# A change to a kernel

A Trainium2 kernel in raw Bass. Each change is traced through the code before it is run; then its result is given, and at the end why.

## The inputs

From the reference program:

~~~python
D_MODEL = 1024
BATCH = 1
SEQ = 512
DEPTH = 1
DEC_BATCH = 1
DEC_SEQ = 32
PAST_LEN = 256
CHUNK = 64
N_META = 16
D_CONV = D_MODEL
CONV_K = 31
N_HEADS = 16
HEAD_DIM = D_MODEL // N_HEADS
D_ATTN = N_HEADS * HEAD_DIM
D_FF = 4 * D_MODEL
Q_BLOCK = 128
EPS = 1e-6
ATTN_SCALE = HEAD_DIM ** -0.5
OFF_Q = 2 * D_CONV
OFF_K = OFF_Q + D_ATTN
OFF_V = OFF_K + D_ATTN
OFF_G = OFF_V + D_ATTN
D_IN = OFF_G + 2 * D_MODEL
kernel_name = "stickbreak_conformer_hybrid_step"
_drawn_inputs = setup_inputs
def setup_inputs(seed: int = 0) -> dict:
    key = jax.random.key(seed)
    ks = jax.random.split(key, 20)
    nrm = jax.random.normal
    f32 = jnp.float32
    return {
        "x_prompt": nrm(ks[0], (BATCH, SEQ, D_MODEL), f32),
        "x_sample": nrm(ks[1], (DEC_BATCH, DEC_SEQ, D_MODEL), f32),
        "cache_k": nrm(ks[2], (DEPTH, DEC_BATCH, PAST_LEN, N_HEADS, HEAD_DIM), f32),
        "cache_v": nrm(ks[3], (DEPTH, DEC_BATCH, PAST_LEN, N_HEADS, HEAD_DIM), f32),
        "cache_conv": 0.5 * nrm(ks[4], (DEPTH, DEC_BATCH, CONV_K - 1, D_CONV), f32),
        "meta": nrm(ks[5], (N_META, D_MODEL), f32),
        "g_mix": 1.0 + 0.1 * nrm(ks[6], (DEPTH, D_MODEL), f32),
        "w_in": nrm(ks[7], (DEPTH, D_MODEL, D_IN), f32) * D_MODEL ** -0.5,
        "w_dw": nrm(ks[8], (DEPTH, CONV_K, D_CONV), f32) * CONV_K ** -0.5,
        "b_dw": 0.02 * nrm(ks[9], (DEPTH, D_CONV), f32),
        "g_ln_conv": 1.0 + 0.1 * nrm(ks[10], (DEPTH, D_CONV), f32),
        "b_ln_conv": 0.02 * nrm(ks[11], (DEPTH, D_CONV), f32),
        "w_pw2": nrm(ks[12], (DEPTH, D_CONV, D_MODEL), f32) * D_CONV ** -0.5,
        "w_out": nrm(ks[13], (DEPTH, D_MODEL, D_MODEL), f32) * D_MODEL ** -0.5,
        "g_mlp": 1.0 + 0.1 * nrm(ks[14], (DEPTH, D_MODEL), f32),
        "w_up": nrm(ks[15], (DEPTH, D_MODEL, D_FF), f32) * D_MODEL ** -0.5,
        "w_down": nrm(ks[16], (DEPTH, D_FF, D_MODEL), f32) * D_FF ** -0.5,
        "g_final": 1.0 + 0.1 * nrm(ks[17], (D_MODEL,), f32),
    }
def setup_inputs(seed=0):
    import zlib
    import numpy as np
    out = dict(_drawn_inputs(seed))
    spreads = {}
    factors = {'b_dw': 4.637, 'b_ln_conv': 8.0}
    for name, (base, spread) in spreads.items():
        noise = np.random.default_rng([zlib.crc32(name.encode()), seed]).standard_normal(out[name].shape)
        drawn = base * np.exp(spread * noise) if base else spread * noise
        out[name] = __import__('jax').numpy.asarray(drawn.astype(out[name].dtype))
    for name, factor in factors.items():
        out[name] = (out[name] * factor).astype(out[name].dtype)
    return out
~~~

## The kernel

This version passes the check below. Parts that the changes do not touch are left out, as marked.

~~~python
from contextlib import ExitStack
import concourse.bass as bass
from concourse import mybir
P = 128
ACT = mybir.ActivationFunctionType
ALU = mybir.AluOpType
F32 = mybir.dt.float32
F32R = mybir.dt.float32r
BF16 = mybir.dt.bfloat16
D = 1024
KC = D // P
HEADS, HD = 16, 64
META, SEQ, DEC = 16, 512, 32
# ... lines 14 to 18 left out
TOK = META + SEQ + DEC
OUTTOK = SEQ + DEC
HALF, HALFO = TOK // 2, OUTTOK // 2
# ... lines 22 to 35 left out
KT = [(0, 0, 512, 0), (1, 0, 400, 112), (2, 0, 272, 240), (2, 304, 144, 368)]
LAST, N_LAST = (1, 400), META + DEC
S_CACHE0, S_CACHE1, S_OWN = (2, 272), (2, 448), (1, 416)
BANKS = (0, 2, 1)
BANK_COLS = (512, 448, 480)
S_PV = 448
def build(nc, x_prompt, x_sample, cache_k, cache_v, cache_conv, meta, g_mix, w_in, w_dw, b_dw,
# ... lines 43 to 60 left out
    with ExitStack() as ctx:
        def sb(name, shape, dt=F32, where=ctx):
            return where.enter_context(nc.sbuf_tensor(name, shape, dt))
        def sem(name):
            return ctx.enter_context(nc.semaphore(name))
# ... lines 66 to 92 left out
        S1, S2, CC = slice(0, 400), slice(400, 672), slice(672, 704)
# ... lines 94 to 110 left out
        ck_tok = sb("ck_tok", [P, 2, P], where=loop)
        start = ExitStack()
        x_tok = sb("x_tok", [P, 5, D], where=start)
        cw_rows = sb("cw_rows", [PAD + TAPS, D], where=start)
        vec_rows = sb("vec_rows", [6 * KC, P], where=start)
        mat_f = sb("mat_f", [P, 5, P], where=start)
        diag = sb("diag", [P, 5, P], where=start)
        start.close()
        qT = sb("qT", [P, OUTTOK], where=loop)
        ckT = sb("ckT", [P, 2 * P], where=loop)
        a_sb = sb("a_sb", [P, TOK], where=loop)
        gate_b = sb("gate_b", [P, TOK], where=loop)
        sp = sb("sp", [P, 3, 512], where=loop)
# ... lines 124 to 130 stand in the diff
        glu_tok = sb("glu_tok", [92, P], where=loop)
        cv_tok = sb("cv_tok", [P, 2, P], where=loop)
        CTX_CACHE = PAD + META + SEQ
        CTX_S = CTX_CACHE + PAD
        CONV_COLS = CTX_S + DEC - META - PAD
        conv_in = sb("conv_in", [P, CTX_S + DEC], where=loop)
        acc = sb("acc", [P, 2, CONV_COLS], where=loop)
        cw_cur = sb("cw_cur", [P, PAD + TAPS], where=loop)
        bdw_cur = sb("bdw_cur", [P, 1], where=loop)
        gate_a = sb("gate_a", [P, OUTTOK], where=loop)
        q_hi = sb("q_hi", [P, OUTTOK], F32R, where=loop)
        q_lo = sb("q_lo", [P, OUTTOK], F32R, where=loop)
        loop.close()
# ... lines 144 to 154 left out
        dense = ctx.enter_context(nc.psum_tensor("dense", [P, 2, 2, 512], F32))
        z = ctx.enter_context(nc.psum_tensor("z", [P, 3, 512], F32))
        pv = ctx.enter_context(nc.psum_tensor("pv", [P, 512], F32))
# ... lines 158 to 161 left out
        ck_loaded, cv_loaded = sem("ck_loaded"), sem("cv_loaded")
# ... lines 163 to 178 left out
        vtok_kept, ktok_kept, glutok_kept = sem("vtok_kept"), sem("ktok_kept"), sem("glutok_kept")
        z_scored, abs_done, exp_done, log_done = sem("z_scored"), sem("abs_done"), sem("exp_done"), sem("log_done")
        sp_done, sphi_done, splo_done = sem("sp_done"), sem("sphi_done"), sem("splo_done")
        cum_done, prob_done, pv_done = sem("cum_done"), sem("prob_done"), sem("pv_done")
        mix_s_done, mix_done, gates_done = sem("mix_s_done"), sem("mix_done"), sem("gates_done")
# ... lines 184 to 208 left out
        def _(sync):
            for t, dst, src in ((0, x_tok[0:META, 0, :], meta), (0, x_tok[META:P, 0, :], xp[0:P - META]),
                                (1, x_tok[:, 1, :], xp[P - META:2 * P - META]), (2, x_tok[:, 2, :], xp[2 * P - META:3 * P - META]),
                                (3, x_tok[:, 3, :], xp[3 * P - META:4 * P - META]),
                                (4, x_tok[0:META, 4, :], xp[4 * P - META:SEQ]), (4, x_tok[META:META + DEC, 4, :], xs)):
                sync.dma_start(dst, src).then_inc(x_loaded[t], 16)
            for n, v in enumerate((g_mix, b_dw, g_ln_conv, b_ln_conv, g_mlp)):
                sync.dma_start(vec_rows[n * KC:(n + 1) * KC, :], v[0].rearrange("(k p) -> k p", p=P)).then_inc(rows_loaded, 16)
            sync.dma_start(vec_rows[5 * KC:, :], g_final.rearrange("(k p) -> k p", p=P)).then_inc(rows_loaded, 16)
            sync.dma_start(cw_rows[0:PAD, :], cache_conv[0, 0]).then_inc(rows_loaded, 16)
            sync.dma_start(cw_rows[PAD:, :], w_dw[0]).then_inc(rows_loaded, 16)
            BASE = [2 * KC, 3 * KC, 4 * KC, 0, KC, 6 * KC]
            def loads(i, first):
                for u in range(LOOP_UNITS):
                    if not (first and u < RING_LOOP):
                        sync.wait_ge(lo_done, LOOP_UNITS * i + u - 2)
                    sync.dma_start(w_raw[:, u % RING_LOOP], win_v[:, :, bass.ds(BASE[u] + i, 1), :].rearrange("p k n c -> p k (n c)")).then_inc(raw_loop[u], 16)
                    if u == 0:
                        if not first:
                            sync.wait_ge(ckT_kept, i)
# ... lines 229 to 235 stand in the diff
                loads(i, False)
            for n in range(4):
                sync.wait_ge(lo_done, N_LOOP + n - 2)
                if n == RING_LOOP:
                    sync.wait_ge(splo_done, 4 * HEADS)
                sync.dma_start(w_raw[:, n], win_v[:, :, 5 * KC + n, :]).then_inc(raw_loop[n] if n < RING_LOOP else raw_post[n], 16)
            def load_group(g, view):
                for n in range(4):
                    sync.wait_ge(lo_done, N_LOOP + 4 * g + n - 3)
                    sync.dma_start(w_raw[:, n], view(n)).then_inc(raw_post[n], 16)
            load_group(1, lambda n: win_v[:, :, 5 * KC + 4 + n, :])
            for first_group, view in ((2, wpw_v), (4, wout_v)):
# ... lines 248 to 260 left out
            sync.dma_start(y_sample[0], y_tok[0:DEC, 4, :]).then_inc(y_out, 16)
            sync.wait_ge(y_out, 16 * 5)
        @block.gpsimd
        def _(pool):
# ... lines 265 to 283 left out
            select(neg_own, [[1, DEC]], META - 1, -1, NEG)
            select(neg_own, [[0, DEC]], META + DEC - 1, -1, 0.0)
            select(neg_own, [[0, DEC]], META + DEC + META - 1, -1, NEG)
            select(neg_own, [[0, DEC]], -META, 1, NEG)
            M0 = META + DEC
# ... lines 289 to 297 left out
            for n, m in enumerate((tri, negones, own_all, own_own, cache_meta)):
# ... lines 299 to 315 left out
        def _(pe):
            def claim(slot, n):
                pe.wait_ge(emptied[slot], n)
            def passes(wslot, slot, m_hi, m_lo, c0, half, k):
                for n, (w, m) in enumerate(((w_hi, m_hi), (w_hi, m_lo), (w_lo, m_hi))):
                    for h in range(2):
                        mm = nc.tensor.matmul(dense[:, slot, h, 0:half], w[:, wslot, k, :], m[:, k, c0 + h * half:c0 + (h + 1) * half],
                                              start=(k == 0 and n == 0), stop=(k == KC - 1 and n == 2))
                return mm
            def dense_unit(wslot, slot, m_hi, m_lo, c0, half, chunk_ready=None):
                for k in range(KC):
                    if chunk_ready is not None:
                        pe.wait_ge(chunk_ready[0], chunk_ready[1] + k)
                    mm = passes(wslot, slot, m_hi, m_lo, c0, half, k)
                mm.then_inc(tile_done, 1)
# ... lines 331 to 334 left out
            for t in range(X_TILES):
                n = P if t < 4 else META + DEC
# ... lines 337 to 339 left out
                for k in range(KC):
                    mm = nc.tensor.transpose(dense[:, t % 2, k // 4, (k % 4) * P:(k % 4) * P + n], x_tok[0:n, t, k * P:(k + 1) * P], ident[0:n, 0:n])
                mm.then_inc(tile_done, 1)
# ... lines 343 to 346 left out
            for t in range(X_TILES):
                n = P if t < 4 else META + DEC
                pe.wait_ge(diag_done, t + 1)
                dst = z[:, 2, t * P:(t + 1) * P] if t < 4 else pv[:, 0:n]
                mm = nc.tensor.matmul(dst, ones[0:n, :], diag[0:n, t, 0:n], start=(t in (0, 4)), stop=True, skip_group_check=True)
            mm.then_inc(spread, 1)
# ... lines 353 to 356 left out
            def scores(i, hh, first=False):
                r = slice(hh * HD, (hh + 1) * HD)
                if hh == 0:
# ... lines 360 to 362 left out
                def score(bank, off, keys, q0, q1, start=False):
                    return nc.tensor.matmul(z[:, bank, off:off + q1 - q0], keys, qT[r, q0:q1], start=start, stop=False, skip_group_check=True)
                def score_split(bank, off, j, q0, start=False):
                    for n, (kp, qp) in enumerate(((k_hi, q_hi), (k_hi, q_lo), (k_lo, q_hi))):
                        nc.tensor.matmul(z[:, bank, off:off + SEQ - q0], kp[r, j * P:(j + 1) * P], qp[r, q0:SEQ], start=(start and n == 0), stop=False, skip_group_check=True)
                def mask(bank, off, m):
                    return nc.tensor.matmul(z[:, bank, off:off + m.shape[1]], ident_b[:], m, start=False, stop=False, skip_group_check=True)
                score(*S_CACHE0, ckT[r, 0:P], SEQ, OUTTOK, start=True)
                score(*S_CACHE1, ckT[r, P:2 * P], SEQ, OUTTOK)
                score_split(0, 0, 0, 0, start=True)
                mask(0, 0, neg_diag[:, META:P]).then_inc(z_scored, 1)
                for j in (2, 3):
                    bank, off, _, q0 = KT[j]
                    score_split(bank, off, j, q0)
                    mm = mask(bank, off, neg_diag[:])
                mm.then_inc(z_scored, 1)
                if hh == 0 and not first:
                    pe.wait_ge(mix_s_done, i)
                bank, off, _, q0 = KT[1]
                score_split(bank, off, 1, q0, start=True)
                mask(bank, off, neg_diag[:])
                score(*LAST, kT[r, 4 * P:5 * P], SEQ - META, OUTTOK)
                mask(*LAST, neg_last[:]).then_inc(z_scored, 1)
            def cumulate(head):
                pe.wait_ge(splo_done, 4 * head + 4)
                def add(m, dst, n, parts, src):
                    for part_ in parts:
                        mm = nc.tensor.matmul(z[:, dst[0], dst[1]:dst[1] + n], m[:], part_[src], start=False, stop=False, skip_group_check=True)
                    return mm
                def own(m, dst, n, src):
                    return add(m, dst, n, (sp_hi, sp_lo), (slice(None), src[0], slice(src[1], src[1] + n)))
                def summed(m, dst, n, src):
                    return add(m, dst, n, (sums_hi, sums_lo), (slice(None), src))
                n1, n2, n3 = (KT[j][2] for j in (1, 2, 3))
                own(tri, (0, 0), SEQ, (0, 0))
                own(tri, (2, 0), BANK_COLS[2], (2, 0))
                own(tri, (1, 0), n1, (1, 0))
                own(own_own, LAST, N_LAST, LAST)
                own(negones, (2, n2 - n3), n3 + DEC, KT[3][0:2])
                for cache in (S_CACHE0, S_CACHE1):
                    own(own_all, (2, cache[1] - META), N_LAST, LAST)
# ... lines 404 to 423 stand in the diff
                    mm = nc.tensor.transpose(dense[:, slot, t // 4, (t % 4) * P:(t % 4 + 1) * P], src[:, t * P:(t + 1) * P], ident[:])
                return mm
            def keys_back(i, slot):
                pe.wait_ge(glu_done, i + 1)
                turn_back(kT, slot)
                return nc.tensor.transpose(dense[0:92, slot, 1, P:2 * P], conv_in[:, CTX_CACHE - PAD:CTX_S + DEC], ident[:])
            def cache_keys(i):
                pe.wait_ge(ck_loaded, 16 * (i + 1))
                for t in range(2):
                    mm = nc.tensor.transpose(dense[:, 0, 1, (2 + t) * P:(3 + t) * P], ck_tok[:, t, :], ident[:])
                return mm
            def turn(i, prev=None):
                first = prev is None
# ... lines 437 to 439 left out
                if first:
# ... lines 441 to 456 left out
                    k_end.then_inc(tile_done, 1)
                else:
                    pe.wait_ge(gb_log, i)
                    unit(0, 0, True)
                    pe.wait_ge(ga_log, i)
                    unit(1, 1)
                pe.wait_ge(q_kept, i + 1)
                if not first:
                    keys_back(prev, 0)
                cache_keys(i).then_inc(tile_done, 1)
                if not first:
                    cumulate(2 * i - 1)
# ... lines 469 to 475 stand in the diff
                pe.wait_ge(v_kept, i + 1)
                turn_back(vT, 0).then_inc(tile_done, 1)
                unit(3, 1)
                pe.wait_ge(vtok_kept, i + 1)
                unit(4, 0)
# ... lines 481 to 487 stand in the diff
                turn(before + 1, before)
            def unit(g, n, m_hi, m_lo, ready=None):
                pe.wait_ge(lo_done, N_LOOP + 4 * g + n + 1)
                claim(n % 2, X_EMPTIED[n % 2] + 2 * g + n // 2)
                dense_unit(n, n % 2, m_hi, m_lo, 0, HALFO, ready)
            def group(g, m_hi, m_lo, ready=None):
                for n in range(4):
                    unit(g, n, m_hi, m_lo, ready)
            def gate_conv(f):
                pe.wait_ge(lo_done, N_LOOP + f + 1)
                if f >= 3:
                    claim(f % 2, X_EMPTIED[f % 2] + f // 2)
                dense_unit(f % RING, f % 2, r_hi, r_lo, META, HALFO)
            pe.wait_ge(gb_log, KC)
            gate_conv(0)
            pe.wait_ge(ga_log, KC)
            gate_conv(1)
            claim(0, X_EMPTIED[0] + 1)
            keys_back(KC - 1, 0).then_inc(tile_done, 1)
# ... lines 507 to 513 stand in the diff
            for h in range(2):
                mm = nc.tensor.matmul(z[:, h, 0:HALFO], ones[:], sum_y[:, h * HALFO:(h + 1) * HALFO], start=True, stop=True)
            mm.then_inc(mean_done, 1)
            for f in (4, 5):
                gate_conv(f)
            pe.wait_ge(ssum_done, KC)
            for h in range(2):
                mm = nc.tensor.matmul(z[:, h, 0:HALFO], ones[:], sum_sq[:, h * HALFO:(h + 1) * HALFO], start=True, stop=True)
            mm.then_inc(var_done, 1)
            for f in (6, 7):
                gate_conv(f)
            with pe.Fori(2, 4) as g:
                group(g, s_hi, s_lo, (s_ready, 1))
# ... lines 527 to 531 left out
            for h in range(2):
                mm = nc.tensor.matmul(z[:, h, 0:HALFO], ones[:], n32[:, 1, h * HALFO:(h + 1) * HALFO], start=True, stop=True)
            mm.then_inc(ss2_done, 1)
            for n in range(1, 4):
                unit(6, n, s_hi, s_lo)
            def tokens_back(f):
# ... lines 538 to 540 left out
                for t in range(4):
                    dst = pv if t == 3 else z[:, t]
                    mm = nc.tensor.transpose(dst[:, (f % 4) * P:(f % 4 + 1) * P], xT[:, f, META + t * P:META + (t + 1) * P], ident[:])
                mm.then_inc(turned, 1)
            def sample_back(f):
                pe.wait_ge(xg_done, f + 1)
                return nc.tensor.transpose(dense[0:DEC, 0, f // 4, (f % 4) * P:(f % 4 + 1) * P], xT[:, f, META + SEQ:], ident[:])
# ... lines 548 to 567 left out
            for t in range(5):
                n = P if t < 4 else DEC
                mm = nc.tensor.matmul(dense[0:n, 1, 0, t:t + 1], n32[:, 1, t * P:t * P + n], ones[:, 0:1], start=(t == 0), stop=True, skip_group_check=True)
            mm.then_inc(ss2_done, 1)
        @block.scalar
        def _(act):
            def high(s, raw_sem, raw_count, free_tile):
# ... lines 575 to 577 left out
                nc.scalar.activation(w_hi[:, s], w_raw[:, s], ACT.Copy).then_inc(hi_done, 1)
            act.preload_act_table_set("natural_log_exp_and_others")
            for t in range(X_TILES):
                n = P if t < 4 else META + DEC
# ... lines 582 to 587 left out
            LAST_TOK = META + DEC
# ... lines 589 to 595 left out
            nc.scalar.activation(cw[:].rearrange("p k r -> p (k r)"), z[:, 0, 0:KC * 61], ACT.Copy).then_inc(rows_kept, 1)
            high(1, raw_loop[1], 16, None)
            act.wait_ge(spread, 1)
            nc.scalar.activation(rstd[:, 0:4 * P], z[:, 2], ACT.Copy)
            nc.scalar.activation(rstd[:, 4 * P:], pv[:, 0:TOK - 4 * P], ACT.Copy).then_inc(rstd_done, 1)
            def inverse_root(psum_sem, count, step, cols, half):
                act.wait_ge(psum_sem, count)
                nc.scalar.activation(cols2(rstd[:, 0:cols], half), z[:, 0:2, 0:half], ACT.Ln, scale=1.0 / D, bias=eps_col[:, 0:1]).then_inc(ln_step, 1)
                act.wait_ge(ln_step, step)
                nc.scalar.activation(rstd[:, 0:cols], rstd[:, 0:cols], ACT.Exp, scale=-0.5).then_inc(rstd_done, 1)
            def split_high(n, cols, ready, ready_count, dst, done):
                act.wait_ge(ready, ready_count)
                nc.scalar.activation(dst, n32[:, n % 2, 0:cols], ACT.Copy).then_inc(done, 1)
            for k in range(KC):
                split_high(k, TOK, n32_done, k + 1, r_hi[:, k, :], nhi_done)
            high(2, raw_loop[2], 16, None)
            def log_sigmoid_parts(src, dst, half, tile_n, s_abs, s_exp, s_ln, count):
                act.wait_ge(tile_done, tile_n)
                nc.scalar.activation(cols2(dst, half), src, ACT.Abs).then_inc(s_abs, 1)
                act.wait_ge(s_abs, count)
# ... lines 616 to 622 stand in the diff
                    nc.scalar.activation(ez[:, b, 0:c], z[:, b, 0:c], ACT.Abs).then_inc(abs_done, 1)
                def e(n):
                    b, c = BANKS[n], BANK_COLS[BANKS[n]]
                    act.wait_ge(abs_done, 3 * head + n + 1)
                    nc.scalar.activation(ez[:, b, 0:c], ez[:, b, 0:c], ACT.Exp, scale=-1.0).then_inc(exp_done, 1)
                def l(n):
                    b, c = BANKS[n], BANK_COLS[BANKS[n]]
                    act.wait_ge(exp_done, 3 * head + n + 1)
                    nc.scalar.activation(ez[:, b, 0:c], ez[:, b, 0:c], ACT.Ln, bias=1.0).then_inc(log_done, 1)
# ... lines 632 to 638 stand in the diff
                for step, n in ((a, 0), (a, 1), (e, 0), (a, 2), (e, 1), (l, 0), (e, 2), (l, 1), (l, 2), (h, 0), (h, 1), (h, 2), (hs, 0)):
# ... lines 640 to 646 stand in the diff
                    nc.scalar.activation(prob[:, b, 0:c], z[:, b, 0:c], ACT.Exp).then_inc(prob_done, 1)
            def rows_out(buf, prompt, sample, i):
                n = bass.ds(i, 1)
                act.dma_start(prompt[0:4 * P, n, :].rearrange("(t p) n c -> p t (n c)", p=P), buf[:, 0:4, :]).then_inc(kv_out, 16)
                act.dma_start(prompt[4 * P:4 * P + META, n, :].rearrange("t n c -> t (n c)"), buf[0:META, 4, :]).then_inc(kv_out, 16)
                act.dma_start(sample[:, n, :].rearrange("t n c -> t (n c)"), buf[META:META + DEC, 4, :]).then_inc(kv_out, 16)
            def unturn(tile_n, dst, slot):
                act.wait_ge(tile_done, tile_n)
                nc.scalar.activation(dst[:, 0:4, :].rearrange("p t c -> p (t c)"), dense[:, slot, 0, :], ACT.Copy)
                return nc.scalar.activation(dst[:, 4, :], dense[:, slot, 1, 0:P], ACT.Copy)
            def attn_gate(i):
                log_sigmoid_parts(psum2(1, HALFO), gate_a[:], HALFO, tile(i, T_G) + 1, ga_abs, ga_exp, ga_ln, i + 1)
            def attn_gate_end(i):
                act.wait_ge(ga_log, i + 1)
                nc.scalar.activation(gate_a[:], gate_a[:], ACT.Exp).then_inc(ga_done, 1)
            def keys_out(i, tile_n, slot):
                act.wait_ge(kv_out, 16 * (8 * i + 3))
                unturn(tile_n, k_tok, slot)
                nc.scalar.activation(glu_tok[:], dense[0:92, slot, 1, P:2 * P], ACT.Copy).then_inc(ktok_kept, 1)
# ... lines 666 to 669 left out
            def turn(i, prev=None):
                first = prev is None
                def high_ahead(u):
                    free = tile(i, UNIT_TILE[u - RING_LOOP]) + 1
                    high(u % RING_LOOP, raw_loop[u % LOOP_UNITS], 16 * (i + 1 + u // LOOP_UNITS), free)
                act.wait_ge(tile_done, tile(i, T_Q) + 1)
                nc.scalar.activation(cols2(q_hi[:], HALFO), psum2(0, HALFO), ACT.Copy, scale=HD ** -0.5)
                nc.scalar.activation(cols2(qT[:], HALFO), psum2(0, HALFO), ACT.Copy, scale=HD ** -0.5).then_inc(qhi_done, 1)
                if not first:
                    high_ahead(3)
                act.wait_ge(tile_done, tile(i, T_K) + 1)
                nc.scalar.activation(cols2(k_hi[:], HALF), psum2(1, HALF), ACT.Copy).then_inc(khi_done, 1)
                if first:
                    high_ahead(3)
                high_ahead(4)
                act.wait_ge(tile_done, tile(i, T_KC) + 1)
# ... lines 686 to 692 stand in the diff
                        act.wait_ge(kv_out, 16 * 8 * i)
# ... lines 694 to 700 stand in the diff
                log_sigmoid_parts(psum2(0, HALF), gate_b[:], HALF, tile(i, T_B) + 1, gb_abs, gb_exp, gb_ln, i + 1)
# ... lines 702 to 712 stand in the diff
            def high_post(g, n):
                high((n + 2) % RING, raw_post[(n + 2) % RING], 16 * g if n == 0 else 16 * (g + 1), FIRST_POST + 4 * g + n - 1)
            def post_group(g, body, last=False):
                for n in range(4):
                    if not (last and n >= 2):
                        high_post(g, n)
                    body(n)
            def gate_conv(f, func, tile_n=None):
                act.wait_ge(tile_done, tile_n or FIRST_POST + f + 1)
                nc.scalar.activation(cols2(gate_c[:, f, :], HALFO), psum2(f % 2, HALFO), func).then_inc(emptied[f % 2], 1)
            def squares(ks):
                for k in ks:
                    act.wait_ge(centred, k + 1)
                    if k >= 2:
                        act.wait_ge(ssum_done, k - 1)
                    nc.scalar.activation(part[:, k % 2, :], yconv[:, k, :], ACT.Square).then_inc(ysq_done, 1)
            def silu(ks):
                for k in ks:
                    act.wait_ge(u_done, k + 1)
                    nc.scalar.activation(n32[:, k % 2, 0:OUTTOK], yconv[:, k, :], ACT.Silu, bias=vec(B_LN, k)).then_inc(silu_done, 1)
                    act.wait_ge(silu_done, k + 1)
# ... lines 734 to 740 stand in the diff
            high_post(0, 2)
            high_post(0, 3)
            gate_conv(2, ACT.Sigmoid)
            high_post(1, 0)
            gate_conv(3, ACT.Sigmoid)
            high_post(1, 1)
            squares(range(0, 5))
            gate_conv(4, ACT.Sigmoid)
            squares(range(5, KC))
            high_post(1, 2)
            act.preload_act_table_set("natural_log_exp_and_others")
            gate_conv(5, ACT.Copy)
            inverse_root(var_done, 1, 2, OUTTOK, HALFO)
# ... lines 754 to 757 left out
            gate_conv(6, ACT.Copy)
            silu(range(4, KC))
            gate_conv(7, ACT.Copy)
# ... lines 761 to 763 left out
            def post(first, last, body):
                with act.Fori(first, last) as g:
                    post_group(g, lambda n: body(g, 4 * (g - first) + n, n))
            def merge(g, f, n):
                act.wait_ge(m_done, f + 1)
                nc.scalar.activation(r_hi[:, bass.ds(f, 1), 0:OUTTOK].rearrange("p n c -> p (n c)"), n32[:, n % 2, 0:OUTTOK], ACT.Copy).then_inc(mhi_done, 1)
            post(2, 4, merge)
            act.preload_act_table_set("natural_log_exp_and_others")
            def out_squares(g, f, n):
# ... lines 773 to 775 left out
                nc.scalar.activation(s_hi[:, fs, :].rearrange("p n c -> p (n c)"), x_cur, ACT.Copy, scale=vecs[:, bass.ds(G_MLP * KC + f, 1)]).then_inc(uhi_done, 1)
# ... lines 777 to 779 left out
            def up(g, f, n, half):
# ... lines 781 to 785 left out
                nc.scalar.activation(hi[:, bass.ds(f - KC * half, 1), 0:OUTTOK].rearrange("p n c -> p (n c)"), n32[:, n % 2, 0:OUTTOK], ACT.Copy).then_inc(uhi_done, 1)
# ... lines 787 to 804 left out
            def half_back(t):
                act.wait_ge(turned, 4)
                nc.scalar.activation(y_tok[:, t, 0:D // 2], pv[:] if t == 3 else z[:, t], ACT.Copy).then_inc(half_kept, 1)
            for f in range(KC):
# ... lines 809 to 816 left out
                nc.scalar.activation(xT[:, f, META:], xT[:, f, META:], ACT.Copy, scale=vec(G_FINAL, f)).then_inc(xg_done, 1)
# ... lines 818 to 822 left out
            nc.scalar.activation(rstd_tok[0:DEC, 4:5], dense[0:DEC, 1, 0, 4:5], ACT.Ln, scale=1.0 / D, bias=eps_col[0:DEC, 0:1]).then_inc(ln_step, 1)
            act.wait_ge(ln_step, 4)
            nc.scalar.activation(rstd_tok[:, 0:4], rstd_tok[:, 0:4], ACT.Exp, scale=-0.5)
            nc.scalar.activation(rstd_tok[0:DEC, 4:5], rstd_tok[0:DEC, 4:5], ACT.Exp, scale=-0.5).then_inc(rstd_done, 1)
            act.wait_ge(rstd_done, 4)
            for t in (2, 3):
                nc.scalar.activation(y_tok[:, t, D // 2:], pv[:] if t == 3 else z[:, t], ACT.Copy, scale=rstd_tok[:, t:t + 1]).then_inc(y_by_act, 1)
                nc.scalar.activation(y_tok[:, t, 0:D // 2], y_tok[:, t, 0:D // 2], ACT.Copy, scale=rstd_tok[:, t:t + 1]).then_inc(y_by_act, 1)
            nc.scalar.activation(y_tok[0:DEC, 4, D // 2:], dense[0:DEC, 0, 1, :], ACT.Copy, scale=rstd_tok[0:DEC, 4:5]).then_inc(y_by_act, 1)
        @block.vector
        def _(dve):
            nc.vector.memset(eps_col[:], EPS).then_inc(eps_set, 1)
            def keep_x(t):
                n = P if t < 4 else META + DEC
# ... lines 837 to 841 left out
            for t in range(X_TILES):
                n = P if t < 4 else META + DEC
# ... lines 844 to 861 left out
            dve.wait_ge(emptied[0], X_EMPTIED[0])
            dve.wait_ge(rstd_done, 1)
            normalise()
            dve.wait_ge(zeroed, 4)
            def conv(i, taps):
                for k in taps:
                    src, w, dst = conv_in[:, META + k:META + k + CONV_COLS], cw_cur[:, PAD + k:PAD + k + 1], acc[:, k % 2, :]
                    if k < 2:
                        nc.vector.tensor_scalar(dst, src, w, None, ALU.mult).then_inc(tap_done, 1)
                    else:
                        dve.wait_ge(tap_done, TAPS * i + k - 1)
                        nc.vector.scalar_tensor_tensor(dst, src, w, dst, ALU.mult, ALU.add).then_inc(tap_done, 1)
# ... lines 874 to 880 stand in the diff
                dve.wait_ge(ga_ln, i + 1)
                nc.vector.scalar_tensor_tensor(cols2(gate_a[:], HALFO), psum2(1, HALFO), 0.0, cols2(gate_a[:], HALFO), ALU.min, ALU.subtract).then_inc(ga_log, 1)
            def conv_end(i):
                y_cur = yconv[:, bass.ds(i, 1), :].rearrange("p n c -> p (n c)")
                dve.wait_ge(tap_done, TAPS * (i + 1))
                nc.vector.scalar_tensor_tensor(y_cur[:, 0:SEQ], acc[:, 0, 0:SEQ], bdw_cur[:, 0:1], acc[:, 1, 0:SEQ], ALU.add, ALU.add)
                nc.vector.scalar_tensor_tensor(y_cur[:, SEQ:], acc[:, 0, CONV_COLS - DEC:], bdw_cur[:, 0:1], acc[:, 1, CONV_COLS - DEC:], ALU.add, ALU.add).then_inc(y_done, 1)
                dve.wait_ge(y_done, i + 1)
                nc.vector.tensor_tensor(sum_y[:], sum_y[:], y_cur, ALU.add).then_inc(sumy_done, 1)
            CONV = [range(a, b) for a, b in ((0, 8), (8, 11), (11, 12), (12, 13), (13, 16), (16, 24), (24, 27), (27, 28), (28, 29), (29, TAPS))]
            def turn(i, prev=None):
                first = prev is None
# ... lines 893 to 909 stand in the diff
                    nc.vector.tensor_tensor(sums[:, CC], sp[:, 2, S_CACHE0[1]:S_CACHE0[1] + DEC], sp[:, 2, S_CACHE1[1]:S_CACHE1[1] + DEC], ALU.add)
                    nc.vector.tensor_copy(sums[:, 0:n1 - n2], sp[:, 1, 0:n1 - n2]).then_inc(sums_step, 1)
                    dve.wait_ge(sums_step, 2 * head + 1)
                    last = sums[:, S2.stop - META:S2.stop]
                    nc.vector.tensor_tensor(last, last, sp[:, 1, LAST[1]:LAST[1] + META], ALU.add).then_inc(sums_step, 1)
                    dve.wait_ge(sums_step, 2 * head + 2)
                    nc.vector.tensor_tensor(sums[:, n1 - n2:n1], sp[:, 1, n1 - n2:n1], sums[:, S2], ALU.add).then_inc(sums_done, 1)
                def sums_low(head):
                    dve.wait_ge(sumshi_done, head + 1)
                    nc.vector.tensor_tensor(sums_lo, sums, sums_hi.bitcast(F32), ALU.subtract).then_inc(splo_done, 1)
                def keep_keys(t, slot, dst, kept):
                    dve.wait_ge(tile_done, tile(i, t) + 1)
                    nc.vector.tensor_copy(cols2(dst[:, 0:TOK], HALF), psum2(slot, HALF))
                    nc.vector.tensor_copy(dst[:, TOK:TOK + META], dense[:, slot, 0, 0:META]).then_inc(kept, 1)
                dve.wait_ge(qhi_done, i + 1)
                nc.vector.scalar_tensor_tensor(cols2(q_lo[:], HALFO), psum2(0, HALFO), HD ** -0.5, cols2(q_hi[:].bitcast(F32), HALFO), ALU.mult, ALU.subtract).then_inc(q_kept, 1)
                conv_before(4)
                dve.wait_ge(khi_done, i + 1)
                nc.vector.tensor_tensor(cols2(k_lo[:], HALF), psum2(1, HALF), cols2(k_hi[:].bitcast(F32), HALF), ALU.subtract)
                dve.wait_ge(tile_done, tile(i, T_KC) + 1)
                nc.vector.tensor_copy(cols2(kT[:, 0:TOK], HALF), psum2(1, HALF))
                nc.vector.tensor_copy(kT[:, TOK:TOK + META], dense[:, 1, 0, 0:META]).then_inc(k_kept, 1)
                conv_before(5)
                keep_keys(T_V, 1, vT, v_kept)
                if not first:
# ... lines 935 to 946 stand in the diff
                    conv_end(prev)
                n = bass.ds(i, 1)
                nc.vector.tensor_copy(cw_cur[:], cw[:, n, :].rearrange("p n c -> p (n c)"))
                nc.vector.tensor_copy(bdw_cur[:], vecs[:, bass.ds(B_DW * KC + i, 1)])
                nc.vector.tensor_copy(conv_in[:, CTX_CACHE:CTX_S], cw[:, n, 0:PAD].rearrange("p n c -> p (n c)")).then_inc(cur_done, 1)
                dve.wait_ge(gb_ln, i + 1)
                nc.vector.scalar_tensor_tensor(cols2(gate_b[:], HALF), psum2(0, HALF), 0.0, cols2(gate_b[:], HALF), ALU.min, ALU.subtract).then_inc(gb_log, 1)
                dve.wait_ge(gb_done, i + 1)
                nc.vector.tensor_tensor(conv_in[:, PAD:CTX_CACHE], a_sb[:, 0:META + SEQ], gate_b[:, 0:META + SEQ], ALU.mult)
                nc.vector.tensor_tensor(conv_in[:, CTX_S:], a_sb[:, META + SEQ:], gate_b[:, META + SEQ:], ALU.mult).then_inc(glu_done, 1)
                dve.wait_ge(glu_done, i + 1)
                dve.wait_ge(cur_done, i + 1)
                conv(i, CONV[0])
# ... lines 960 to 971 stand in the diff
                turn(before + 1, before)
            for taps in CONV[4:]:
                conv(KC - 1, taps)
            conv_end(KC - 1)
            gate_mix(KC - 1)
            nc.vector.memset(sum_sq[:], 0.0).then_inc(mean_kept, 1)
            dve.wait_ge(mean_done, 1)
            nc.vector.tensor_scalar(cols2(rstd[:, 0:OUTTOK], HALFO), z[:, 0:2, 0:HALFO], 1.0 / D, None, ALU.mult).then_inc(mean_kept, 1)
            dve.wait_ge(mean_kept, 2)
            for k in range(KC + 1):
                if k < KC:
                    nc.vector.tensor_tensor(yconv[:, k, :], yconv[:, k, :], rstd[:, 0:OUTTOK], ALU.subtract).then_inc(centred, 1)
                if k >= 1:
# ... lines 985 to 987 left out
                    nc.vector.tensor_tensor(sum_sq[:], sum_sq[:], part[:, (k - 1) % 2, :], ALU.add).then_inc(ssum_done, 1)
# ... lines 989 to 995 left out
            with dve.Fori(2, 4) as g:
                for n in range(4):
# ... lines 998 to 1006 left out
                    nc.vector.tensor_tensor(n32[:, n % 2, 0:OUTTOK], part[:, n % 2, :], mixed[:, fs, :].rearrange(flat), ALU.add).then_inc(m_done, 1)
# ... lines 1008 to 1010 left out
            def residual(tile_n, slot, x_cur):
                dve.wait_ge(tile_done, tile_n)
                nc.vector.tensor_tensor(cols2(x_cur, HALFO), psum2(slot, HALFO), cols2(x_cur, HALFO), ALU.add).then_inc(emptied[slot], 1)
            def add_square(count):
                dve.wait_ge(x2sq_done, count)
                nc.vector.tensor_tensor(n32[:, 1, 0:OUTTOK], n32[:, 1, 0:OUTTOK], n32[:, 0, 0:OUTTOK], ALU.add).then_inc(x2sum_done, 1)
# ... lines 1017 to 1069 left out
            nc.vector.tensor_scalar(y_tok[0:DEC, 4, 0:D // 2], dense[0:DEC, 0, 0, :], rstd_tok[0:DEC, 4:5], None, ALU.mult).then_inc(y_by_dve, 1)
_INS = ["x_prompt", "x_sample", "cache_k", "cache_v", "cache_conv", "meta", "g_mix", "w_in", "w_dw", "b_dw",
        "g_ln_conv", "b_ln_conv", "w_pw2", "w_out", "g_mlp", "w_up", "w_down", "g_final"]
_OUTS = [(1, SEQ, D), (1, DEC, D), (1, 1, META + SEQ, HEADS, HD), (1, 1, META + SEQ, HEADS, HD), (1, 1, PAD, D),
         (1, 1, DEC, HEADS, HD), (1, 1, DEC, HEADS, HD), (1, 1, PAD, D)]
def kernel(**inputs):
# ... lines 1076 to 1084 left out
    for n, shape in enumerate(_OUTS):
# ... lines 1086 to 1089 left out
~~~

## The check

Each version is built for the chip and then run in the instruction-level simulator with its race detector on. The run must end, and the outputs must be finite and agree with the reference within bounds. A version can fail by a data race, a semaphore race, a deadlock, NaN or inf, wrong values, a read of memory that it has not written, or a refusal by the build. The simulator fills memory that was never written with NaN and refuses most reads of bytes that still belong to an earlier tile.

## Change 1, to the kernel above

~~~diff
--- before.py
+++ after.py
@@ -124,7 +124,7 @@
         ez = sb("ez", [P, 3, 512], where=loop)
         sp_hi = sb("sp_hi", [P, 3, 512], F32R, where=loop)
         sp_lo = sb("sp_lo", [P, 3, 512], F32R, where=loop)
-        prob = ez
+        heads2 = (sp, ez)
         kT = sb("kT", [P, KEYS], where=loop)
         v_tok = sb("v_tok", [P, 5, P], where=loop)
         k_tok = sb("k_tok", [P, 5, P], where=loop)
@@ -229,7 +229,7 @@
                         sync.dma_start(ck_tok[:], ck_v[:, :, bass.ds(i, 1), :].rearrange("p t n c -> p t (n c)")).then_inc(ck_loaded, 16)
                     if u == 5:
                         if not first:
-                            sync.wait_ge(pv_done, 2 * i)
+                            sync.wait_ge(pv_done, i)
                         sync.dma_start(cv_tok[:], cv_v[:, :, bass.ds(i, 1), :].rearrange("p t n c -> p t (n c)")).then_inc(cv_loaded, 16)
             loads(0, True)
             with sync.Fori(1, KC) as i:
@@ -404,20 +404,21 @@
                 summed(negones, (0, SEQ - n1), n1, S1)
                 summed(negones, (1, n1 - n2), n2, S2)
                 summed(cache_meta, S_OWN, DEC, CC).then_inc(cum_done, 1)
-            def values(i, hh, first=False):
-                r = slice(hh * HD, (hh + 1) * HD)
-                head = 2 * i + hh
-                if hh == 0:
-                    pe.wait_ge(vtok_kept, i + 1)
-                    pe.wait_ge(cv_loaded, 16 * (i + 1))
-                    if not first:
-                        pe.wait_ge(mix_done, i)
-                pe.wait_ge(prob_done, 3 * head + 3)
+            def values(i, first=False):
+                both = [(slice(hh * HD, (hh + 1) * HD), heads2[hh]) for hh in range(2)]
+                pe.wait_ge(vtok_kept, i + 1)
+                pe.wait_ge(cv_loaded, 16 * (i + 1))
+                if not first:
+                    pe.wait_ge(mix_done, i)
+                pe.wait_ge(prob_done, 3 * (2 * i + 1) + 3)
                 for n, (bank, off, cols, q0) in enumerate(KT):
-                    nc.tensor.matmul(pv[r, q0:SEQ], v_tok[:, n, r], prob[:, bank, off:off + cols], start=(n == 0), stop=False, skip_group_check=True)
-                nc.tensor.matmul(pv[r, SEQ - META:SEQ], v_tok[:, 4, r], prob[:, LAST[0], LAST[1]:LAST[1] + META], start=False, stop=True, skip_group_check=True)
-                for n, ((bank, off), v) in enumerate(((S_CACHE0, cv_tok[:, 0, r]), (S_CACHE1, cv_tok[:, 1, r]), (S_OWN, v_tok[:, 4, r]))):
-                    mm = nc.tensor.matmul(z[r, 1, S_PV:S_PV + DEC], v, prob[:, bank, off:off + DEC], start=(n == 0), stop=(n == 2), skip_group_check=True)
+                    for r, prob in both:
+                        nc.tensor.matmul(pv[r, q0:SEQ], v_tok[:, n, r], prob[:, bank, off:off + cols], start=(n == 0), stop=False, skip_group_check=True)
+                for r, prob in both:
+                    nc.tensor.matmul(pv[r, SEQ - META:SEQ], v_tok[:, 4, r], prob[:, LAST[0], LAST[1]:LAST[1] + META], start=False, stop=True, skip_group_check=True)
+                for n, ((bank, off), v) in enumerate(((S_CACHE0, cv_tok[:, 0]), (S_CACHE1, cv_tok[:, 1]), (S_OWN, v_tok[:, 4]))):
+                    for r, prob in both:
+                        mm = nc.tensor.matmul(z[r, 1, S_PV:S_PV + DEC], v[:, r], prob[:, bank, off:off + DEC], start=(n == 0), stop=(n == 2), skip_group_check=True)
                 mm.then_inc(pv_done, 1)
             def turn_back(src, slot):
                 for t in range(5):
@@ -469,7 +470,7 @@
                 pe.wait_ge(k_kept, i + 1)
                 unit(2, 1)
                 if not first:
-                    values(prev, 1)
+                    values(prev)
                 scores(i, 0, first)
                 if not first:
                     pe.wait_ge(ktok_kept, i)
@@ -481,7 +482,6 @@
                 cumulate(2 * i)
                 pe.wait_ge(a_kept, i + 1)
                 unit(5, 1, True)
-                values(i, 0, first)
                 scores(i, 1)
             turn(0)
             with pe.Fori(0, KC - 1) as before:
@@ -507,7 +507,7 @@
             cumulate(2 * KC - 1)
             pe.wait_ge(ktok_kept, KC)
             gate_conv(2)
-            values(KC - 1, 1)
+            values(KC - 1)
             gate_conv(3)
             pe.wait_ge(sumy_done, KC)
             pe.wait_ge(mix_s_done, KC)
@@ -616,7 +616,8 @@
                 nc.scalar.activation(dst, dst, ACT.Exp, scale=-1.0).then_inc(s_exp, 1)
                 act.wait_ge(s_exp, count)
                 nc.scalar.activation(dst, dst, ACT.Ln, bias=1.0).then_inc(s_ln, 1)
-            def softplus_logs(head, between=None):
+            def softplus_logs(head, hh, between=None):
+                ez = heads2[hh]
                 def a(n):
                     b, c = BANKS[n], BANK_COLS[BANKS[n]]
                     act.wait_ge(z_scored, 3 * head + n + 1)
@@ -632,7 +633,7 @@
                 def h(n):
                     b, c = BANKS[n], BANK_COLS[BANKS[n]]
                     act.wait_ge(sp_done, 3 * head + n + 1)
-                    nc.scalar.activation(sp_hi[:, b, 0:c], sp[:, b, 0:c], ACT.Copy).then_inc(sphi_done, 1)
+                    nc.scalar.activation(sp_hi[:, b, 0:c], ez[:, b, 0:c], ACT.Copy).then_inc(sphi_done, 1)
                 def hs(_):
                     act.wait_ge(sums_done, head + 1)
                     nc.scalar.activation(sums_hi, sums, ACT.Copy).then_inc(sumshi_done, 1)
@@ -640,7 +641,8 @@
                     if step is h and n == 0 and between is not None:
                         between()
                     step(n)
-            def probabilities(head):
+            def probabilities(head, hh):
+                prob = heads2[hh]
                 act.wait_ge(cum_done, head + 1)
                 for b in BANKS:
                     c = BANK_COLS[b]
@@ -686,7 +688,7 @@
                 nc.scalar.activation(ckT[:], dense[:, 0, 1, 2 * P:4 * P], ACT.Copy).then_inc(ckT_kept, 1)
                 if not first:
                     keys_out(prev, tile(i, T_KC) + 1, 0)
-                    probabilities(2 * i - 1)
+                    probabilities(2 * i - 1, 1)
                 high_ahead(5)
                 def values_out():
                     if not first:
@@ -694,7 +696,7 @@
                     unturn(tile(i, T_VT) + 1, v_tok, 0).then_inc(vtok_kept, 1)
                     act.wait_ge(vtok_kept, i + 1)
                     rows_out(v_tok, nvp, nvs, i)
-                softplus_logs(2 * i, values_out)
+                softplus_logs(2 * i, 0, values_out)
                 act.wait_ge(tile_done, tile(i, T_A) + 1)
                 nc.scalar.activation(cols2(a_sb[:], HALF), psum2(1, HALF), ACT.Copy).then_inc(a_kept, 1)
                 high_ahead(6)
@@ -702,11 +704,11 @@
                 high_ahead(7)
                 act.wait_ge(gb_log, i + 1)
                 nc.scalar.activation(gate_b[:], gate_b[:], ACT.Exp).then_inc(gb_done, 1)
-                probabilities(2 * i)
+                probabilities(2 * i, 0)
                 attn_gate(i)
                 high_ahead(8)
                 attn_gate_end(i)
-                softplus_logs(2 * i + 1)
+                softplus_logs(2 * i + 1, 1)
             turn(0)
             with act.Fori(0, KC - 1) as before:
                 turn(before + 1, before)
@@ -734,7 +736,7 @@
                     nc.scalar.activation(s_hi[:, k, :], n32[:, k % 2, 0:OUTTOK], ACT.Copy).then_inc(nhi_done, 1)
             gate_conv(0, ACT.Copy, FIRST_POST)
             keys_out(KC - 1, FIRST_POST + 2, 0)
-            probabilities(2 * KC - 1)
+            probabilities(2 * KC - 1, 1)
             high_post(0, 1)
             act.preload_act_table_set("sigmoid_and_others")
             gate_conv(1, ACT.Sigmoid, FIRST_POST + 1)
@@ -874,7 +876,7 @@
             def gate_mix(i):
                 mixed_cur = mixed[:, bass.ds(i, 1), :].rearrange("p n c -> p (n c)")
                 dve.wait_ge(ga_done, i + 1)
-                dve.wait_ge(pv_done, 2 * (i + 1))
+                dve.wait_ge(pv_done, i + 1)
                 nc.vector.tensor_tensor(mixed_cur[:, SEQ:], z[:, 1, S_PV:S_PV + DEC], gate_a[:, SEQ:], ALU.mult).then_inc(mix_s_done, 1)
                 nc.vector.tensor_tensor(mixed_cur[:, 0:SEQ], pv[:], gate_a[:, 0:SEQ], ALU.mult).then_inc(mix_done, 1)
             def attn_gate(i):
@@ -893,17 +895,20 @@
                 def conv_before(n):
                     if not first:
                         conv(prev, CONV[n])
-                def softplus_sum(head, n):
+                def softplus_sum(head, n, hh):
+                    sp = heads2[hh]
                     b, c = BANKS[n], BANK_COLS[BANKS[n]]
                     dve.wait_ge(log_done, 3 * head + n + 1)
-                    nc.vector.scalar_tensor_tensor(sp[:, b, 0:c], z[:, b, 0:c], 0.0, ez[:, b, 0:c], ALU.max, ALU.add).then_inc(sp_done, 1)
-                def softplus_low(head, n):
+                    nc.vector.scalar_tensor_tensor(sp[:, b, 0:c], z[:, b, 0:c], 0.0, sp[:, b, 0:c], ALU.max, ALU.add).then_inc(sp_done, 1)
+                def softplus_low(head, n, hh):
+                    sp = heads2[hh]
                     b, c = BANKS[n], BANK_COLS[BANKS[n]]
                     dve.wait_ge(sphi_done, 3 * head + n + 1)
                     nc.vector.tensor_tensor(sp_lo[:, b, 0:c], sp[:, b, 0:c], sp_hi[:, b, 0:c].bitcast(F32), ALU.subtract).then_inc(splo_done, 1)
                 n1, n2, n3 = (KT[j][2] for j in (1, 2, 3))
                 o3 = KT[3][1]
-                def tile_sums(head):
+                def tile_sums(head, hh):
+                    sp = heads2[hh]
                     dve.wait_ge(sp_done, 3 * head + 3)
                     nc.vector.tensor_copy(sums[:, S2.start:S2.start + n2 - n3], sp[:, 2, 0:n2 - n3])
                     nc.vector.tensor_tensor(sums[:, S2.stop - n3:S2.stop], sp[:, 2, n2 - n3:n2], sp[:, 2, o3:o3 + n3], ALU.add)
@@ -935,12 +940,12 @@
                     gate_mix(prev)
                 conv_before(6)
                 for n in range(3):
-                    softplus_sum(2 * i, n)
+                    softplus_sum(2 * i, n, 0)
                     if n < 2:
                         conv_before(7 + n)
-                tile_sums(2 * i)
+                tile_sums(2 * i, 0)
                 for n in range(3):
-                    softplus_low(2 * i, n)
+                    softplus_low(2 * i, n, 0)
                 sums_low(2 * i)
                 conv_before(9)
                 if not first:
@@ -960,12 +965,12 @@
                 attn_gate(i)
                 conv(i, CONV[1])
                 for n in range(3):
-                    softplus_sum(2 * i + 1, n)
+                    softplus_sum(2 * i + 1, n, 1)
                     if n < 2:
                         conv(i, CONV[2 + n])
-                tile_sums(2 * i + 1)
+                tile_sums(2 * i + 1, 1)
                 for n in range(3):
-                    softplus_low(2 * i + 1, n)
+                    softplus_low(2 * i + 1, n, 1)
                 sums_low(2 * i + 1)
             turn(0)
             with dve.Fori(0, KC - 1) as before:
~~~

### Trace

1. The diff, hunk by hunk.
- `prob = ez` becomes `heads2 = (sp, ez)`: two existing [P, 3, 512] SBUF buffers, one per head of the pair.
- sync: the `cv_tok` reload waits for `pv_done` at `i` instead of `2 * i`.
- `values(i)` does both heads, touching pv, z bank 1 columns 448:480, `v_tok`, `cv_tok`, and one `pv_done` per pair.
- PE `turn`: `values(prev, 1)` becomes `values(prev)`; `values(i, 0, first)` between `unit(5, 1, True)` and `scores(i, 1)` is removed; the tail calls `values(KC - 1)`.
- scalar: `softplus_logs` and `probabilities` take `hh` and work in `heads2[hh]`; `h` reads it.
- vector: `gate_mix` waits for `pv_done` at `i + 1`; `softplus_sum`, `softplus_low` and `tile_sums` use `heads2[hh]`, in place.

2. Names and space. `heads2` is defined in `build` before any engine block. No tensor is added, so space does not grow. Inside `softplus_logs`, local `ez` shadows the outer one for `a`, `e`, `l` and `h`; `probabilities` and `values` bind `prob` locally. Every new name has a definition.

3. Does the in-place softplus read the right bytes? The scalar engine writes Abs, Exp, Ln into the head's buffer, each waiting on the previous count. Vector waits `log_done` at `3 * head + n + 1`, then writes `max(z, 0) + sp` over the same elements, at equal addresses for input and output. `h(n)` waits `sp_done` before its Copy. `softplus_low` and `tile_sums` wait on `sphi_done` and `sp_done`. The old two-buffer values are reproduced, and each step has its wait.

4. Does the probability write destroy softplus data still needed? `probabilities(2i, 0)` waits `cum_done` 2i+1. `cumulate(2i)` waits `splo_done` at 8i+4, which includes the three `softplus_low` writes and `sums_low`; `sums_low` waits `sumshi_done`, which follows `sums_done` from `tile_sums`. All readers of `heads2[0]` are finished, and cumulate itself reads only `sp_hi`, `sp_lo` and the sums. Safe.

5. Do head 0's probabilities survive until `values(i)` in turn i+1? Between the two, head 1 runs in `ez`, so `sp` is untouched. The next writer of `sp` is Abs in `softplus_logs(2(i+1), 0)`, waiting `z_scored` 6i+7, which the PE raises in `scores(i+1, 0)` after `values(i)`. Matmuls complete in program order according to the Trainium skill's TensorE page, so that increment implies the reads are over. For `ez`, Abs of head 2i+1 waits `z_scored` from `scores(i, 1)`, issued after `values(i-1)`. Both WAR edges hold.

6. Counts for `pv_done`. It now rises once per pair. `gate_mix(0)` waits 1, `gate_mix(3)` waits 4, `gate_mix(7)` waits 8; `values(7)` in the tail makes 8. The sync reload in trip i waits i, raised by `values(i-1)` in PE turn i. That call follows `unit(2, 1)`, and the unit-5 weights are sent before the wait, so the blocked queue withholds only units 6 and up. No cycle appears. `values(i)` waits `mix_done` i: `gate_mix(i-1)` ran in vector turn i. That closes too.

7. PSUM flags in the new `values`. Head 0 writes partitions 0-63 and head 1 writes 64-127, so each `start=(n == 0)` clears bits only in its own two quadrants. Interleaving the heads therefore does not break either group. Columns 448:480 of z bank 1 lie beyond `BANK_COLS[1]` = 448. `prob_done` at 6i+6 means no probability read of z remains when those writes happen. In turn i+1, `scores(i+1, 0)` waits `mix_s_done` i+1 before restarting bank 1. Sound.

8. The removed call. The old `values(i, 0, first)` carried waits: `vtok_kept` i+1, `cv_loaded` 16(i+1), `mix_done` i, and `prob_done` at `3 * head + 3` = 6i+3. The first three reappear in the moved call or are repeated earlier in the turn. The fourth did a second job: it held `scores(i, 1)` until the scalar engine had read z for head 2i.

Question: does anything else order `probabilities(2i, 0)`, which reads `z[:, b, 0:c]` for banks 0, 2, 1, before `scores(i, 1)` writes those banks with `start=True`? PE now runs `cumulate(2 * i)`, `pe.wait_ge(a_kept, i + 1)`, `unit(5, 1, True)`, `scores(i, 1)`.

9. Tracing the candidates. `a_kept` is raised by the scalar Copy into `a_sb`, after `softplus_logs(2 * i, 0, ...)` but before `high_ahead(6)`, the gate_b log-sigmoid, `high_ahead(7)`, the `gb_log` wait, the gate_b Exp, and only then `probabilities(2 * i, 0)`. So it says nothing about the reads. `unit(5, 1, True)` needs unit 5's weights, whose high part is `high_ahead(5)`, also earlier. Its output is consumed by `attn_gate(i)`, which comes after the probabilities, so it cannot supply a backward edge. In `scores`, the `mix_s_done` wait applies to `hh == 0` only. Three lines of `scores` are left out below `if hh == 0:`; the old order never needed a `prob_done` wait there for head 1, and nothing printed provides one.

10. Numbers. Turn 0: PE has waited on no `prob_done` at all when `scores(0, 1)` begins; 3 would be needed. Turn 3: the latest wait is `values(2)`, count 18; 21 would be needed. Turn 7: latest 42, needed 45. The first score of head 1 writes z bank 2, columns 272 on, `start=True`, then bank 0, while the scalar engine may still be before or inside its Exp reads.

Only a single 48-matmul unit separates PE from the writes, whereas the scalar engine still has two weight conversions, three gate passes, a vector round trip and an Exp to do first. The overlap is thus likely in time as well as unordered. The PSUM page says different engines on one bank and quadrant must be kept apart by semaphore, and that TensorE does not stall by itself.

11. Would head 1's own chain be delayed enough? `softplus_logs(2i+1)` follows the probabilities on the scalar queue, but it consumes `z_scored`; it does not hold back the PE. For `scores(i, 0)`, by contrast, `values(prev)` still supplies `prob_done` 6i. The hole is only at head 1.

12. Weighing. Buffer reuse, counts, flags and the sync reload all hold. The unmatched access is z: scalar Exp reads of head 2i against PE score writes of head 2i+1, unordered from turn 0 onward. Overwritten scores would also give wrong probabilities, but the unordered access is met first, with the race detector on. The remaining doubt is the unseen lines in `scores`. The forecast is a data race on PSUM z.

Verdict before the run: it fails with a data race (chance of passing: 6 in 100).

### Result

The version failed with a data race.

~~~text
PsumBankConflict: PSUM bank conflict (core 0): PE WRITE(z) and the earlier Activation READ(z) both use PSUM bank 6, partitions 0-31, and nothing orders them: the earlier instruction is Activation instruction #57 and engine PE is only synchronized with Activation instructions through #49.
Prior Instruction I-4548 : ACT Activation out=[dt.float32@sp_set+1024:[[1536, 128], [1, 480]]] in=[dt.float32@z_set+1024:[[1536, 128], [1, 480]], 0, 1, 0] func=ActivationFunctionType.Exp  update:S[prob_done]++1
Current Instruction I-1063 :  PE Matmult out=[dt.float32@z_set+1296:[[1536, 128], [1, 32]]] in=[dt.float32@qT_set+35328:[[544, 64], [1, 32]], dt.float32@ckT_set+16384:[[256, 64], [1, 128]]] start_tensor_calc=True stop_tensor_calc=False tile_size=(64, 128) tile_position=(64, 0) 
  Fil
~~~

## Trying a fix

Steps 8 to 10 found it. Activation #57 is `probabilities(0, 0)` reading z bank 2 (z_set+1024); the PE write at z_set+1296 is `S_CACHE0` of `scores(i, 1)`, 2*512+272. PE knows Activation only through #49. Missing is `prob_done` at 6*i+3 before those scores.

~~~diff
--- before.py
+++ after.py
@@ -483,4 +483,5 @@
                 pe.wait_ge(a_kept, i + 1)
                 unit(5, 1, True)
+                pe.wait_ge(prob_done, 6 * i + 3)
                 scores(i, 1)
             turn(0)
~~~

Three increments per head make 6*i+3 the end of head 2i's Exp reads. The old `values(i, 0, first)` made the same wait at this point, after `cumulate(2 * i)` and `unit(5, 1, True)`, so no new cycle arises, and both heads keep their joint `values`. The remaining risk is the tail: head 14's probabilities now stay in `sp` until `values(KC - 1)`, and left-out declarations may put a later tensor on those bytes. Chance of passing: 82 in 100.

The patched version passed the check.

The pass confirms that ordering head 1's scores behind head 2i's Exp reads cures the fault and uncovers no second one; the patched version was not run on a chip. It adds a little more order than needed: bank 2 is read by 6i+2, yet its scores also wait for bank 1. It gives up that overlap, and keeps the joint `values`. The tail overlap feared in the forecast, a guess at left-out declarations, did not show.

## Why change 1 failed

The rule is in the Trainium skill's PSUM page: two engines on one bank × quadrant must be kept apart by a semaphore. Before the change, `pe.wait_ge(prob_done, 3 * head + 3)` inside `values(i, 0, first)` did that for `scores(i, 1)`, although it was written for the probabilities. A chip would be exposed too: it neither arbitrates nor stalls, and new scores could replace z before Exp reads it.

The trace in hindsight. Steps 8 to 10 decided it. The counts recompute: 3, 21 and 45 needed in turns 0, 3 and 7, against none, 18 and 42 waited.

The left-out lines below `if hh == 0:` were an open doubt; the message shows that they did not order this access. Step 9's link from unit 5 to `high_ahead(5)` rests partly on left-out lines. The pass of the patched version supports the buffer, count and flag checks of steps 3 to 7 in the simulator.

To carry over. When a call is moved later on an engine's queue, list each wait inside it and check which following instruction relied on it, including one guarding a different buffer, such as PSUM scores another engine is still reading.
